# A change to a kernel

A Trainium2 kernel in Tile for eight cores. Each change is traced through the code before it is run; then its result is given, and at the end why.

## The inputs

From the reference program:

~~~python
D_MODEL = 2048
BATCH = 1
SEQ = 256
DEPTH = 2
CHUNK = 64
Q_BLOCK = 128
EPS = 1e-6
M_HEADS = 4
M_DQK = 128
M_DV = 256
F_HEADS = 8
F_DH = 128
G_HEADS = 4
G_DK = 256
G_DV = 512
G_RANK = 16
G_TAU = 16.0
D_FF = 5632
CONV_W = 3
N_EVEN = (DEPTH + 1) // 2
N_ODD = DEPTH // 2
EVEN_SIZES = (M_HEADS * M_DQK, M_HEADS * M_DQK, M_HEADS * M_DV, M_HEADS * M_DV, 2 * M_HEADS,
              F_HEADS * F_DH, F_HEADS * F_DH, F_HEADS * F_DH, F_HEADS)
EVEN_IN = sum(EVEN_SIZES)
EVEN_OUT = M_HEADS * M_DV + F_HEADS * F_DH
ODD_SIZES = (G_HEADS * G_DK, G_HEADS * G_DK, G_HEADS * G_DV, G_HEADS * G_DV, G_RANK)
ODD_IN = sum(ODD_SIZES)
ODD_OUT = G_HEADS * G_DV
kernel_name = "hybrid_mlstm_fox_gla_convffn_block"
~~~

The reference program's inputs, by name, type and shape, before any split over the cores:

~~~text
x: bfloat16 [1, 256, 2048]
c: bfloat16 [1, 2048]
ada_w: bfloat16 [2, 2048, 12288]
ada_b: bfloat16 [2, 12288]
norm_w: bfloat16 [2, 4, 2048]
even_in_w: bfloat16 [1, 2048, 6160]
m_gate_b: bfloat16 [1, 8]
m_norm_w: bfloat16 [1, 1024]
fox_f_b: bfloat16 [1, 8]
even_out_w: bfloat16 [1, 2048, 2048]
odd_in_w: bfloat16 [1, 2048, 6160]
gla_a_w2: bfloat16 [1, 16, 1024]
gla_a_b: bfloat16 [1, 1024]
gla_norm_w: bfloat16 [1, 2048]
odd_out_w: bfloat16 [1, 2048, 2048]
ffn_in_w: bfloat16 [2, 2048, 11264]
ffn_conv_w: bfloat16 [2, 3, 1, 11264]
ffn_conv_b: bfloat16 [2, 11264]
ffn_out_w: bfloat16 [2, 5632, 2048]
~~~

## The kernel

This version passes the check below. Parts that the changes do not touch are left out, as marked.

~~~python
from contextlib import ExitStack
import concourse.bass as bass
from concourse import mybir
BF = mybir.dt.bfloat16
F32 = mybir.dt.float32
I32 = mybir.dt.int32
AF = mybir.ActivationFunctionType
ALU = mybir.AluOpType
AX = mybir.AxisListType
ET = mybir.EngineType
GROUPS = [list(range(8))]
EPS = 1e-6
P = 128
TB = 128
NT = 16
RING_W = 4
RING_V = 16
NEG = -1.0e30
BIG = 1.0e30
MMT = 1.06
def input_shard_spec():
    return {}
class Order:
    def __init__(self):
        self.now = 0.0
        self.free = {"pe": 0.0, "dve": 0.0, None: 0.0}
        self.gens = []
        self.held = {"at": 0, "mm": 0, "st": 0}
    def add(self, gen, ready=0.0, prio=0, eng="pe"):
        self.gens.append([gen, ready, prio, eng])
    def room(self, tag):
        return self.held[tag] < (1 if tag == "st" else 2)
    def use(self, eng, t):
        self.free[eng] = max(self.free[eng], self.now) + t
    def run(self):
        while self.gens:
            g = min(self.gens, key=lambda s: (max(s[1], self.free[s[3]]), s[2], s[1]))
            self.now = max(g[1], self.free[g[3]])
            try:
                step = next(g[0])
            except StopIteration:
                self.gens.remove(g)
                continue
            cost, lat, prio = step[:3]
            if cost and g[3]:
                self.free[g[3]] = self.now + cost
            g[1] = self.now + cost + lat
            g[2] = prio
            g[3] = step[3] if len(step) > 3 else "pe"
def kernel(tc, ins, outs):
    nc = tc.nc
    with tc.manual_schedule(engines={ET.PE, ET.Activation, ET.DVE, ET.SP}):
        build(tc, nc, ins, outs)
def build(tc, nc, ins, outs):
# ... lines 55 to 57 left out
    hd = pid // 2
    od = Order()
    ready = set()
    st = ExitStack()
    with st:
# ... lines 63 to 72 left out
        V, S, T, G = nc.vector, nc.scalar, nc.tensor, nc.gpsimd
# ... lines 74 to 76 left out
        def after(i, prev):
            tc.add_manual_dep(
                i.ins, prev.ins.name,
                mybir.DependencyInfo(mybir.DependencyClass.Sync, mybir.DependencyReason.DATA),
                reason="pace the weight stream")
        dma_clock = [2.0]
        def load(dst, src, us):
            np = 4 if us > 2.0 else 2 if us > 1.3 else 1
            n = dst.shape[1] // np
            for p in range(np):
                sl = slice(p * n, (p + 1) * n)
                i = nc.sync.dma_start(out=dst[:, sl], in_=src[:, sl])
                if gate:
                    after(i, gate.pop())
# ... lines 91 to 98 left out
        def chunk(shape, src, name, us=None):
            n = 2 * P
            for d in shape[1:]:
                n *= d
            if n <= 4096 * P:
                t = ring_v.tile(shape, BF, tag="v", name=name)
            else:
                t = ring_w.tile(shape, BF, tag="w%d" % (n // P), name=name)
            load(t[:], src, us or n / 0.315e6)
            return t, dma_clock[0] + 1.0
        def wait_for(*chunks):
            t = max(c[1] for c in chunks)
            return max(0.0, t - od.now)
        crow = cst.tile([P, 16], BF, name="crow")
        nc.sync.dma_start(out=crow[:], in_=ins["c"][0, :].rearrange("(j p) -> p j", p=P))
        xr = [act.tile([P, 2048], BF, tag="A", name="xr") for _ in range(2)]
        load(xr[0][:], ins["x"][0, 0:TB, :], 1.6)
        ada = ins["ada_w"]
        def ada_chunks(l, off, n, kk, name):
            return [chunk([P, kk, n], ada[l, P * kk * k:P * kk * (k + 1), bass.ds(off, n)].rearrange("(j p) c -> p j c", p=P), name)
                    for k in range(16 // kk)]
        w_a0a = ada_chunks(0, pid * 512, 512, 4, "wa0")
        load(xr[1][:], ins["x"][0, TB:2 * TB, :], 1.6)
        xo = [act.tile([NT, 2048], BF, tag="C", name="xo") for _ in range(2)]
        ew = ins["even_in_w"]
        def cols(w, off, n, rows=slice(None)):
            return w[0, rows, bass.ds(off, n)].rearrange("(j p) c -> p j c", p=P)
        w_g = cst.tile([P, 16, 8], BF, name="w_g")
# ... lines 127 to 129 left out
        wfo5 = cst.tile([P, 2048], BF, name="wfo5")
        w_gat = cst.tile([P, 16, 16], BF, name="w_ga")
        aw2 = cst.tile([16, 256], BF, name="aw2")
        def load_tail(l):
            load(wfo5[0:64, :], ins["ffn_out_w"][l, bass.ds(pid * 704 + 640, 64), :], 0.8)
        w_ea = w_eb = w_ec = w_v = w_eo = w_a0b = w_fi = w_a0c = w_fo = w_a1a = w_a1b = w_ga = w_oq = w_ok = w_ov = w_or = w_oo = cr = None
        def load_conv():
            nonlocal cr
            cr = act.tile([8, 1408 + P], BF, tag="C", name="cr")
            for l in range(2):
                for part in range(2):
                    nc.gpsimd.dma_start(out=cr[4 * l:4 * l + 3, 704 * part:704 * part + 704], in_=ins["ffn_conv_w"][l, :, 0, bass.ds(pid * 704 + 5632 * part, 704)])
                    nc.gpsimd.dma_start(out=cr[4 * l + 3:4 * l + 4, 704 * part:704 * part + 704], in_=ins["ffn_conv_b"][l:l + 1, bass.ds(pid * 704 + 5632 * part, 704)])
# ... lines 143 to 150 left out
            def load_ffn_in(l):
                return [[[chunk([P, 8, n], ins["ffn_in_w"][l, r, bass.ds(pid * 704 + 5632 * part + off, n)].rearrange("(j p) c -> p j c", p=P), "wf")
                          for part in range(2)] for r in half_rows] for off, n in ((0, 384), (384, 320))]
            def load_ffn_out(l):
                res = [chunk([P, 2048], ins["ffn_out_w"][l, bass.ds(pid * 704 + k * P, P), :], "wfo") for k in range(5)]
                if l == 0:
                    load_tail(l)
                return res + [(wfo5, dma_clock[0] + 1.0)]
# ... lines 159 to 169 left out
            def ocols(off):
                return [chunk([P, 8, 256], cols(ow, off, 256, r), "wo") for r in half_rows]
# ... lines 172 to 179 left out
        S.preload_act_table_set("natural_log_exp_and_others")
        def tri(dst, src, keep_upper, fill):
            G.affine_select(out=dst, in_=src, pattern=[[1 if keep_upper else -1, P]], compare_op=ALU.is_ge,
                            fill=fill, base=0, channel_multiplier=-1 if keep_upper else 1)
        one_f = cst.tile([P, P], F32, name="one_f")
        V.memset(one_f[:], 1.0)
        ident_f = cst.tile([P, P], F32, name="ident_f")
        upper = cst.tile([P, P], F32, name="upper")
        tri(upper[:], one_f[:], True, 0.0)
        tri(ident_f[:], upper[:], False, 0.0)
        zero_f = cst.tile([P, P], F32, name="zero_f")
        V.memset(zero_f[:], 0.0)
        maskd = cst.tile([P, P], F32, name="maskd")
        tri(maskd[:], zero_f[:], False, NEG)
        ident = cst.tile([P, P], BF, name="ident")
        V.tensor_copy(ident[:], ident_f[:])
        nupper = cst.tile([P, P], F32, name="nupper")
        V.tensor_scalar(nupper[:], upper[:], -1.0, None, ALU.mult)
        none_f = cst.tile([P, P], F32, name="none_f")
        V.memset(none_f[:], -1.0)
        nwr = cst.tile([P, P], BF, name="nwr")
        nc.gpsimd.dma_start(out=nwr[:], in_=ins["norm_w"][:, :, :].flatten().rearrange("(r c) -> r c", c=P))
        abr = cst.tile([96, 2, P], BF, name="abr")
        for l in range(2):
            nc.gpsimd.dma_start(out=abr[:, l, :], in_=ins["ada_b"][l, :].rearrange("(r c) -> r c", c=P))
        for hf in range(2):
            nc.gpsimd.dma_start(out=xo[hf][:], in_=ins["x"][0, bass.ds(pid * NT + hf * TB, NT), :])
        mgb = cst.tile([P, 8], BF, name="mgb")
        nc.gpsimd.dma_start(out=mgb[:], in_=ins["m_gate_b"][0:1, :].to_broadcast([P, 8]))
        ffb = cst.tile([P, 8], BF, name="ffb")
        nc.gpsimd.dma_start(out=ffb[:], in_=ins["fox_f_b"][0:1, :].to_broadcast([P, 8]))
        srow = cst.tile([6, P], BF, name="srow")
# ... lines 212 to 215 left out
        m2048 = cst.tile([P, P], BF, name="m2048")
        V.memset(m2048[:], 1.0 / 2048)
        m256 = cst.tile([P, P], BF, name="m256")
        V.memset(m256[:], 1.0 / 256)
        m512 = cst.tile([P, 1], BF, name="m512")
        V.memset(m512[:], 1.0 / 512)
        epsc = cst.tile([P, 1], F32, name="epsc")
        V.memset(epsc[:], EPS)
        rtab = cst.tile([P, 8], F32, name="rtab")
        V.memset(rtab[:, 0:4], 1.0)
        V.memset(rtab[:, 4:8], 0.0)
        QS = 128 ** -0.5
        rl = cst.tile([P, 8], F32, name="rl")
# ... lines 229 to 236 left out
        def ptile(shape, dt=F32, pool=None, tag="at"):
            return (pool or ps_at).tile(shape, dt, tag=tag, name="p%s_%s" % (tag, stage[0]))
        stage = ["init"]
        def bank(tag, prio):
            while not od.room(tag):
                yield 0, 0.1, prio
        def hold(tag):
            od.held[tag] += 1
        def release(tag):
            od.held[tag] -= 1
        def allgather(dst, src, pattern, stream):
            with tc.collective(replica_groups=GROUPS, shared_outs=[dst], sems=1, stream=stream) as cc:
                (recv,) = cc.sems
                n = cc.remote_dma_broadcast_einops(dst, src, remote_sem=recv, repeat=pattern)
                cc.wait_inc(recv, n, acquire=[dst])
        def alltoall(dst, src, stream):
            with tc.collective(replica_groups=GROUPS, shared_outs=[dst], sems=1, stream=stream) as cc:
                (recv,) = cc.sems
                n = cc.remote_dma_broadcast_einops(dst, src, remote_sem=recv, rearrange="R p S f -> S p R f")
                cc.wait_inc(recv, n, acquire=[dst])
        def rsqrt(src, n, fast):
            hold("st")
            y = wk.tile([P, n], F32, tag="rs_y", name="rs_y")
            if fast:
                S.activation(y[:], src, AF.Ln, bias=epsc[:])
                S.activation(y[:], y[:], AF.Exp, scale=-0.5)
                release("st")
                yield 0.25, 0.8, 0, "dve"
                return y
            yield 0.25, 0.15, 0, "dve"
            v = wk.tile([P, n], F32, tag="rs_v", name="rs_v")
            V.tensor_scalar(v[:], src, EPS, None, ALU.add)
            release("st")
            yield 0.08, 0.13, 0, "dve"
            V.tensor_scalar(y[:].bitcast(I32), v[:].bitcast(I32), -0.5, float(0x5F3759DF), ALU.mult, ALU.add)
            yield 0.08, 0.13, 0, "dve"
            t = wk.tile([P, n], F32, tag="rs_t", name="rs_t")
            for _ in range(2):
                V.scalar_tensor_tensor(t[:], y[:], -0.5, y[:], ALU.mult, ALU.mult)
                yield 0.09, 0.13, 0, "dve"
                V.tensor_tensor(t[:], t[:], v[:], ALU.mult)
                yield 0.09, 0.13, 0, "dve"
                V.scalar_tensor_tensor(y[:], t[:], 1.5, y[:], ALU.add, ALU.mult)
                yield 0.09, 0.13, 0, "dve"
            return y
        e = cst.tile([P, 16], F32, name="ce")
        S.activation(e[:], crow[:], AF.Exp, scale=-1.0)
        V.tensor_scalar(e[:], e[:], BIG, None, ALU.min)
        S.activation(e[:], e[:], AF.Ln, bias=1.0)
        S.activation(e[:], e[:], AF.Exp, scale=-1.0)
        cond = cst.tile([P, 16], BF, name="cond")
        V.tensor_tensor(cond[:], crow[:], e[:], ALU.mult)
        xm = [None, None]
        xh = [None, None]
        xns = [None, None]
        def prep_x(hf):
            sq = act.tile([P, 2048], BF, tag="B", name="xsq")
            ss = wk.tile([P, 1], F32, name="xss")
            S.activation(sq[:], xr[hf][:], AF.Square, accum_out=ss[:])
            r = wk.tile([P, 1], F32, name="xrs")
            S.activation(r[:], ss[:], AF.Ln, bias=epsc[:], scale=1.0 / 2048)
            S.activation(r[:], r[:], AF.Exp, scale=-0.5)
            xns[hf] = r
        def prep_xn(hf):
            xn = act.tile([P, 2048], BF, tag="B", name="xn")
            V.tensor_scalar(xn[:], xr[hf][:], xns[hf][:], None, ALU.mult)
            xns[hf] = xn
        def prep_xt(hf, xt, g):
            pt = ptile([P, 8, TB], BF)
            for j in range(8):
                T.transpose(pt[:, j, :], xns[hf][:, (8 * g + j) * P:(8 * g + j + 1) * P], ident[:])
            if g == 0:
                V.tensor_copy(xt[:, 8 * g:8 * g + 8, :], pt[:])
            else:
                S.copy(xt[:, 8 * g:8 * g + 8, :], pt[:])
        def prep_own(hf):
            m = cst.tile([P, 16, NT], F32, name="xm%d" % hf)
            pt = ptile([P, 16, NT], BF)
            for j in range(16):
                T.transpose(pt[:, j, :], xo[hf][:, j * P:(j + 1) * P], ident[0:NT, 0:NT])
            V.tensor_copy(m[:], pt[:])
            xm[hf] = m
        def gemv(parts, ntile, name):
            pa = ps_ad.tile([P, 16], F32, tag="ad", name="pad_" + name)
            snd = cst.tile([P, ntile], F32, name=name + "s")
            for chunks, kk, i0, ni in parts:
                for ci, c in enumerate(chunks):
                    w = wait_for(c)
                    if w:
                        yield 0, w, 0
                    for jj in range(kk):
                        k = ci * kk + jj
                        for i in range(ni):
                            T.matmul(pa[:, i0 + i:i0 + i + 1], lhsT=c[0][:, jj, i * P:(i + 1) * P], rhs=cond[:, k:k + 1],
                                     start=(k == 0 and i0 == 0 and i == 0),
                                     stop=(k == 15 and i0 + i == ntile - 1))
                    yield 0.027 * kk * ni, 0, 0
            i = V.tensor_copy(snd[:], pa[:, 0:ntile])
            if name == "mod0a":
                gate.append(i)
                load_rest()
            rcv = cst.tile([P, 8, ntile], F32, name=name + "r")
            allgather(rcv[:], snd[:], "R p f -> S p R f", "mod")
            yield 0, 5.0, 0
            return rcv
        nw = cst.tile([P, P], F32, name="nw")
        ab = cst.tile([P, 2, 96], F32, name="ab")
        def affine(sc, nwcol, name):
            t = cst.tile([P, 16], F32, name=name)
            V.scalar_tensor_tensor(t[:], sc, 1.0, nw[:, nwcol:nwcol + 16], ALU.add, ALU.mult)
            return t[:]
        def gatew(g, nwcol, name):
            t = cst.tile([P, 16], F32, name=name)
            V.tensor_tensor(t[:], g, nw[:, nwcol:nwcol + 16], ALU.mult)
            return t[:]
        def biased(rcv, l, m0, nm, i0, ni, name):
            t = cst.tile([P, 16 * nm], F32, name=name)
            V.tensor_tensor(t[:].rearrange("p (a b) -> p a b", a=8), rcv[:, :, i0:i0 + ni],
                            ab[:, l, 16 * m0:16 * (m0 + nm)].rearrange("p (a b) -> p a b", a=8), ALU.add)
            return t
        M = {}
        prm = cst.tile([P, 6], F32, name="prm")
        weff = cst.tile([P, 2], F32, name="weff")
        gbias = cst.tile([P, 2], F32, name="gbias")
        cw = cst.tile([P, 11, 8], F32, name="cw")
        pm = cst.tile([8, P], F32, name="pm")
        def params_a():
            pt = ptile([P, P], BF)
            T.transpose(pt[:], nwr[:], ident[:])
            V.tensor_copy(nw[:], pt[:])
            pt = ptile([P, 2, 96], BF)
            for l in range(2):
                T.transpose(pt[:, l, :], abr[:, l, :], ident[0:96, 0:96])
            V.tensor_copy(ab[:], pt[:])
            gb2 = cst.tile([P, 2], F32, name="gb2")
            V.tensor_copy(gbias[:, 0:1], mgb[:, bass.ds(q4, 1)])
            V.tensor_copy(gbias[:, 1:2], mgb[:, bass.ds(q4 + 4, 1)])
            V.tensor_copy(gb2[:], ffb[:, bass.ds(q4 * 2, 2)])
            V.tensor_scalar(gb2[:], gb2[:], fx, None, ALU.mult)
            V.scalar_tensor_tensor(gbias[:], gbias[:], ml, gb2[:], ALU.mult, ALU.add)
        def params_b():
            pt = ptile([P, 6], BF)
            T.transpose(pt[:], srow[:], ident[0:6, 0:6])
            V.tensor_copy(prm[:], pt[:])
            V.tensor_scalar(weff[:], prm[:, 0:2], -1.0, ml, ALU.add, ALU.mult)
            V.tensor_scalar(weff[:], weff[:], 1.0, None, ALU.add)
        def params_c():
            V.tensor_copy(cr[:, 1408:1472], cr[:, 640:704])
            V.tensor_copy(cr[:, 1472:1536], cr[:, 1344:1408])
            pt = ptile([P, 11, 8], BF)
            for c in range(11):
                off = c * P if c < 5 else (704 + (c - 5) * P if c < 10 else 1408)
                T.transpose(pt[:, c, :], cr[:, off:off + P], ident[0:8, 0:8])
            V.tensor_copy(cw[:], pt[:])
            ptab = cst.tile([8, 4], F32, name="ptab")
            V.tensor_reduce(ptab[:], ident_f[0:8, 0:8].rearrange("p (a b) -> p a b", b=2), AX.X, ALU.add)
            V.tensor_copy(pm[:], ptab[:, bass.ds(hd, 1)].to_broadcast([8, P]))
        BULK = "bulk"
        def mmv(ap, rhs):
            return ap if len(rhs.shape) == 2 else ap.rearrange("p (a b) -> p a b", b=NT)
        def project(out, wsel, rhs):
            for j in range(16):
                T.matmul(mmv(out, rhs[j]), lhsT=wsel(j), rhs=rhs[j], start=(j == 0), stop=(j == 15))
                if j == 7:
                    yield MMT / 2, 0, BULK
        flip = [0]
        def evac(dst, src):
            flip[0] ^= 1
            if flip[0]:
                V.tensor_copy(dst, src)
            else:
                S.copy(dst, src)
        def outproj(ws, ys, hf, mid=None):
            src = act.tile([P, 8, 16, NT], BF, tag="A", name="a2as")
            pos = []
            def group(g):
                po = ptile([P, 4, TB], F32, ps_yo, "yo")
                for jj in range(4):
                    f = 4 * g + jj
                    for i, (w, y) in enumerate(zip(ws, ys)):
                        T.matmul(po[:, jj, :], lhsT=w[0][:, f * P:(f + 1) * P], rhs=y, start=(i == 0), stop=(i == len(ws) - 1))
                pos.append(po[:].rearrange("p j (s t) -> p s j t", t=NT))
                return 4 * len(ws) * 0.067
            def drain(g, rr):
                dst = src[:, :, 4 * g:4 * g + 4, :]
                if rr is None:
                    evac(dst, pos[g])
                else:
                    V.tensor_tensor(dst, pos[g], rr[:].rearrange("p (s t) -> p s t", t=NT).unsqueeze(2).to_broadcast([P, 8, 4, NT]), ALU.mult)
            rr = None
            if mid:
# ... lines 428 to 435 left out
                drain(3, rr)
            else:
                for g in range(4):
                    t = group(g)
                    drain(g, rr)
                    yield t, 0, 0
            rcv = act.tile([P, 8, 256], BF, tag="C", name="a2ar")
            alltoall(rcv[:], src[:].rearrange("p s j t -> p s (j t)"), "h%d" % hf)
            yield 0, 4.2 + (0.7 if mid else 0.0) + (1.0 if od.now < 150 else 0.0), 0
            return rcv
        def bc_t(col):
            return col.unsqueeze(2).to_broadcast([P, 16, NT])
        def bc_j(row):
            return row.unsqueeze(1).to_broadcast([P, 16, NT])
        def sumsq(sq):
            pss = ptile([P, NT], F32, ps_st, "st")
            for j in range(16):
                T.matmul(pss[:], lhsT=m2048[:], rhs=sq[:, j, :], start=(j == 0), stop=(j == 15))
            return pss
        def residual(rcv, hf, gw, fast, last=False):
            while gw not in M:
                yield 0, 0.3, 0
            yield from bank("st", 0)
            py = ptile([P, 256], F32, ps_st, "st")
            for r in range(8):
                T.matmul(py[:], lhsT=ident[:], rhs=rcv[:, r, :], start=(r == 0), stop=(r == 7))
            y = py[:].rearrange("p (j t) -> p j t", t=NT)
            sq = wk.tile([P, 16, NT], BF, name="sq")
            S.activation(sq[:], y, AF.Square)
            yg = wk.tile([P, 16, NT], F32, tag="M", name="yg")
            V.tensor_tensor(yg[:], y, bc_t(M[gw]), ALU.mult)
            od.use("dve", 0.34)
            yield 1.06, 0.8, 0
            yield from bank("st", 0)
            pss = sumsq(sq)
            r = yield from rsqrt(pss[:], NT, fast)
            V.tensor_tensor(yg[:], yg[:], bc_j(r[:]), ALU.mult)
            yield 0.34, 0.13, 0, "dve"
            if last:
                fb = wk.tile([P, 16, NT], BF, tag="sq", name="fb")
# ... lines 476 to 478 left out
            V.tensor_tensor(xm[hf][:], xm[hf][:], yg[:], ALU.add)
            yield 0.34, 0.13, 0, "dve"
        def renorm(hf, a, sh, fast):
            while a not in M:
                yield 0, 0.3, 0
            sq = wk.tile([P, 16, NT], BF, name="sq")
            S.activation(sq[:], xm[hf][:], AF.Square)
            xa = wk.tile([P, 16, NT], F32, tag="xa", name="xa")
            V.tensor_tensor(xa[:], xm[hf][:], bc_t(M[a]), ALU.mult)
            yield 0.34, 0.2, 0
            yield from bank("st", 0)
            pss = sumsq(sq)
            r = yield from rsqrt(pss[:], NT, fast)
            V.tensor_tensor(xa[:], xa[:], bc_j(r[:]), ALU.mult)
            yield 0.34, 0.13, 0, "dve"
            hs = act.tile([P, 16, NT], BF, name="hs")
            V.tensor_tensor(hs[:], xa[:], bc_t(M[sh]), ALU.add)
            hr = act.tile([P, 8, 16, NT], BF, tag="B", name="hr")
# ... lines 497 to 499 left out
        def rhs_g(t):
            return [t[:, :, j, :] for j in range(16)]
        kT = cst.tile([P, 2, 256], BF, name="kT")
        vtok = cst.tile([P, 2, 256], BF, name="vtok")
        bm = [cst.tile([P, 2, TB], F32, name="bmA"), cst.tile([P, 2, 256], F32, name="bmB")]
        lf = cst.tile([P, 2, 2], F32, name="lf")
        def even(hf, h):
            sl = slice(hf * TB, (hf + 1) * TB)
            ns = (hf + 1) * TB
            D = "dve"
            done = set()
            w = wait_for(w_g)
            if w:
                yield 0, w, BULK
            yield from bank("at", BULK)
            pz = ptile([P, 12])
            hold("at")
            for j in range(16):
                T.matmul(pz[:, 0:8], lhsT=h[:, j, :], rhs=w_g[0][:, j, :], start=(j == 0), stop=(j == 15))
            ii = wk.tile([P, 1], F32, name="ii")
            def gates():
                z = wk.tile([P, 2], F32, name="z")
                c0 = q4 * (role + 1)
                V.tensor_tensor(z[:, 0:1], pz[:, bass.ds(c0, 1)], gbias[:, 0:1], ALU.add)
                V.tensor_tensor(z[:, 1:2], pz[:, bass.ds(q4 * (role + 1) + 4 - role * 3, 1)], gbias[:, 1:2], ALU.add)
                release("at")
                az = wk.tile([P, 2], F32, name="az")
                S.activation(az[:], z[:], AF.Abs)
# ... lines 528 to 530 left out
                ls = wk.tile([P, 2], F32, name="ls")
                V.scalar_tensor_tensor(ls[:], z[:], 0.0, az[:], ALU.min, ALU.subtract)
                V.tensor_tensor(ii[:], z[:, 0:1], ml, ALU.mult)
                dl = wk.tile([P, 1], F32, name="dl")
# ... lines 535 to 538 left out
                done.add("gates")
            od.add(gates(), od.now + 0.5 + 0.2, 0.4, D)
            yield 0.5, wait_for(*w_ea), BULK
            yield from bank("mm", BULK)
            pa = ptile([P, 2, TB], F32, ps_mm, "mm")
            hold("mm")
            for s in range(2):
                yield from project(pa[:, s, :], lambda j: w_ea[j // 8][0][:, j % 8, s * P:(s + 1) * P], h)
                if s == 0:
                    yield MMT / 2, 0, BULK
            tq = wk.tile([P, 2, TB], F32, tag="tq", name="tq")
            og = wk.tile([P, 2, TB], F32, tag="og", name="og")
            def outgate():
                V.tensor_scalar(tq[:], pa[:], fxq, None, ALU.mult)
                S.activation(og[:], pa[:], AF.Exp, scale=nml)
                release("mm")
                yield 0.3, 0.6, 0.5, D
                V.tensor_scalar(og[:], og[:], BIG, ml, ALU.min, ALU.mult)
# ... lines 557 to 562 left out
                yield 0.34, 0, 0.5, D
            od.add(outgate(), od.now + MMT / 2 + 0.2, 0.4, D)
            yield MMT / 2, 0, BULK
            while "gates" not in done:
                yield 0, 0.1, BULK
            yield from bank("at", BULK)
            pbf = ptile([P, 2 * TB + 2])
            hold("at")
            pb = pbf[:, 0:2 * TB].rearrange("p (s t) -> p s t", s=2)
            pf = pbf[:, 2 * TB:2 * TB + 2]
# ... lines 573 to 581 left out
            Fc = wk.tile([P, 2], F32, name="Fc")
            def bias_rows():
                V.tensor_tensor(bm[hf][:, :, ns - TB:ns], pb, maskd[:].unsqueeze(1).to_broadcast([P, 2, P]), ALU.add)
                if hf == 0:
                    S.copy(bm[1][:, :, 0:TB], pb)
                V.tensor_copy(Fc[:], pf)
                release("at")
                yield 0.45, 0, 0.4, D
            od.add(bias_rows(), od.now + 0.3, 0.4, D)
            yield 0.1 + 0.1 * hf, wait_for(w_eb), BULK
            yield from bank("mm", BULK)
            pq2 = ptile([P, 2, TB], F32, ps_mm, "mm")
            hold("mm")
            yield from project(pq2[:, 0, :], lambda j: w_eb[0][:, j, :], h)
            yield MMT / 2, wait_for(w_ec), BULK
            yield from project(pq2[:, 1, :], lambda j: w_ec[0][:, j, :], h)
            qT = wk.tile([P, 2, TB], BF, name="qT")
            def qk():
                V.scalar_tensor_tensor(qT[:], pq2[:, 0:1, :].to_broadcast([P, 2, TB]), mlq, tq[:], ALU.mult, ALU.add)
                tk = wk.tile([P, TB], F32, tag="tmp", name="tk")
                V.tensor_scalar(tk[:], pq2[:, 0, :], fx, None, ALU.mult)
                yield 0.6, 0.13, 0.3, D
                V.scalar_tensor_tensor(kT[:, 0, sl], pq2[:, 1, :], ml, tk[:], ALU.mult, ALU.add)
                S.copy(kT[:, 1, sl], pq2[:, 1, :])
                release("mm")
                yield 0.26, 0.3, 0.3, D
                done.add("qk")
            od.add(qk(), od.now + MMT / 2 + 0.2, 0.3, D)
            yield MMT / 2, wait_for(*w_v), BULK
            yield from bank("mm", BULK)
            pv = ptile([P, 256], F32, ps_mm, "mm")
            for j in range(16):
                T.matmul(pv[:], lhsT=h[:, j, :], rhs=w_v[j // 8][0][:, j % 8, :], start=(j == 0), stop=(j == 15))
                if j in (3, 7, 11):
                    yield 0.52, 0, BULK
            S.copy(vtok[:, hf, :], pv[:])
            yield 0.52, 0, 0
            while "qk" not in done:
                yield 0, 0.1, 0
            yield from bank("at", 0)
            pq = ptile([P, 2, 256])
            hold("at")
            for s in range(2):
                T.matmul(pq[:, s, 0:ns], lhsT=qT[:, s, :], rhs=kT[:, s, 0:ns], start=True, stop=True)
            yield 0.25, 0.25, 0, D
            L = wk.tile([P, 2, 256], F32, tag="L", name="L")
            V.scalar_tensor_tensor(L[:, :, 0:ns], pq[:, :, 0:ns], fx, bm[hf][:], ALU.mult, ALU.add)
            Mt = wk.tile([P, 2, 256], F32, tag="M", name="M")
            S.activation(Mt[:, :, 0:ns], pq[:, :, 0:ns], AF.Identity, scale=ml, bias=fx)
            release("at")
            yield 0.4 + 0.27 * hf, 0.13, 0, D
            mx = wk.tile([P, 8], F32, name="mx")
# ... lines 634 to 636 left out
            W = wk.tile([P, 2, 256], F32, tag="W", name="W")
            for s in range(2):
                S.activation(W[:, s, 0:ns], L[:, s, 0:ns], AF.Exp, bias=mx[:, 2 + s:3 + s])
            eg = wk.tile([P, 2], F32, name="eg")
# ... lines 641 to 653 left out
            sn = wk.tile([P, 2, 256], BF, name="sn")
            for s in range(2):
                V.tensor_scalar(sn[:, s, 0:ns], W[:, s, 0:ns], mx[:, 6 + s:7 + s], None, ALU.mult)
            yield 0.26 + 0.2 * hf, 0.15, 0
            yield from bank("at", 0)
            ptr = ptile([P, 2, 256], BF)
            hold("at")
# ... lines 661 to 664 left out
            sT = wk.tile([P, 2, 256], BF, name="sT")
# ... lines 666 to 669 left out
            ph = ptile([P, 2, TB])
            hold("at")
            for s in range(2):
                for b in range(hf + 1):
                    T.matmul(ph[:, s, :], lhsT=vtok[:, b, s * P:(s + 1) * P], rhs=sT[:, s, b * TB:(b + 1) * TB], start=(b == 0), stop=(b == hf))
            yield 0.2 + 0.13 * hf, 0.2, 0, D
            y = wk.tile([P, 2, TB], BF, name="ymix")
            V.tensor_tensor(y[:], ph[:], og[:], ALU.mult)
            sq = wk.tile([P, 2, TB], BF, name="hsq")
            S.activation(sq[:], ph[:], AF.Square)
            release("at")
            yield 0.34, 0.25, 0
            yield from bank("st", 0)
            pn = ptile([P, TB], F32, ps_st, "st")
            for s in range(2):
                T.matmul(pn[:], lhsT=m256[:], rhs=sq[:, s, :], start=(s == 0), stop=(s == 1))
            rr = wk.tile([P, TB], F32, name="rr")
# ... lines 687 to 689 left out
            def norm():
                yield 0, 0, 0
                return rr
            return y, norm()
        Sb = cst.tile([P, 2, 256], BF, name="Sb")
        ats = [cst.tile([P, TB], BF, name="ats%d" % i) for i in range(2)]
# ... lines 696 to 699 left out
        def odd(hf, hr):
            rhs = rhs_g(hr)
            D = "dve"
            done = set()
            w = wait_for(w_ga)
            if w:
                yield 0, w, BULK
            yield from bank("at", BULK)
            pg = ptile([16, TB], F32)
            yield from project(pg[:], lambda j: w_ga[0][:, j, :], rhs)
            ga = wk.tile([16, TB], BF, name="ga")
            S.copy(ga[:], pg[:])
            hc = act.tile([P, 16, TB], BF, tag="A", name="hc")
            hv = hc[:].rearrange("p j (r t) -> p r j t", t=NT)
            def copy_h():
                for g in range(4):
                    V.tensor_copy(hv[:, 2 * g:2 * g + 2], hr[:, 2 * g:2 * g + 2])
                    yield 0.3, 0, 0.7, D
            yield MMT / 2, wait_for(*w_oq), BULK
            def qkproj(wt, dst, scale):
                yield from bank("mm", BULK)
                pp = ptile([P, 2, TB], F32, ps_mm, "mm")
                hold("mm")
                for t in range(2):
                    yield from project(pp[:, t, :], lambda j: wt[j // 8][0][:, j % 8, t * P:(t + 1) * P], rhs)
                    if t == 0:
                        yield MMT / 2, 0, BULK
                S.activation(dst[:], pp[:], AF.Copy, scale=scale)
                release("mm")
            yield from bank("at", BULK)
            pz = ptile([P, 2, TB])
            hold("at")
            for t in range(2):
                T.matmul(pz[:, t, :], lhsT=aw2[:, t * P:(t + 1) * P], rhs=ga[:], start=True, stop=True)
            qT = wk.tile([P, 2, TB], BF, tag="qT", name="oqT")
            k_T = wk.tile([P, 2, TB], BF, name="okT")
            q1 = wk.tile([P, 2, TB], BF, tag="sn", name="q1")
            k1 = wk.tile([P, 2, TB], BF, tag="sT", name="k1")
            x2 = wk.tile([P, 2, TB], BF, name="x2")
            x3 = wk.tile([P, 2, TB], BF, name="x3")
            IT = 1.0 / 16.0
            def decay():
                z = wk.tile([P, 2, TB], F32, tag="L", name="oz")
                V.tensor_tensor(z[:], pz[:], abg.unsqueeze(2).to_broadcast([P, 2, TB]), ALU.add)
                release("at")
                az = wk.tile([P, 2, TB], F32, tag="W", name="oaz")
                S.activation(az[:], z[:], AF.Abs)
# ... lines 747 to 751 left out
                cum = wk.tile([P, 2, TB], F32, tag="M", name="cum")
# ... lines 753 to 755 left out
                d1 = wk.tile([P, 4, 64], F32, tag="tq", name="d1")
# ... lines 757 to 760 left out
                e1 = wk.tile([P, 2, TB], BF, name="e1")
                e2 = wk.tile([P, 2, TB], BF, name="e2")
# ... lines 763 to 766 left out
                d2 = wk.tile([P, 2, TB], F32, tag="xa", name="d2")
# ... lines 768 to 770 left out
                e3 = wk.tile([P, 2, TB], BF, name="e3")
                S.activation(e3[:], d2[:], AF.Exp, scale=IT)
                e4 = wk.tile([P, 2, TB], BF, name="e4")
                yield 0.34, 0, 0.4, D
                if hf == 0:
                    d3 = wk.tile([P, 2, TB], F32, tag="tq", name="d3")
                    V.tensor_tensor(d3[:], cum[:], cum[:, :, 127:128].to_broadcast([P, 2, TB]), ALU.subtract)
                    S.activation(e4[:], d3[:], AF.Exp, scale=-IT)
                    yield 0.34, 0, 0.4, D
                else:
                    S.activation(e4[:], cum[:], AF.Exp, scale=IT)
                while "qk" not in done:
# ... lines 783 to 789 left out
                yield 0.26, 0, 0.4, D
                V.tensor_tensor(x3[:], k_T[:] if hf == 0 else qT[:], e4[:], ALU.mult)
                yield 0.2, 0.1, 0.4, D
                done.add("x")
            od.add(decay(), od.now + 0.2 + 0.2, 0.4, D)
            od.add(copy_h(), od.now + 2.0, 0.7, D)
            yield from qkproj(w_oq, qT, 1.0 / 16.0)
            yield MMT / 2 + 0.2, wait_for(*w_ok), BULK
# ... lines 798 to 800 left out
            yield 0, wait_for(*w_or), BULK
            yield from bank("mm", BULK)
            pr = ptile([P, 2, TB], F32, ps_mm, "mm")
            hold("mm")
            for s in range(2):
                yield from project(pr[:, s, :], lambda j: w_or[j // 8][0][:, j % 8, s * P:(s + 1) * P], rhs)
                if s == 0:
                    yield MMT / 2, 0, BULK
            gg = wk.tile([P, 2, TB], F32, tag="og", name="gg")
            def outgate():
                eo = wk.tile([P, 2, TB], F32, tag="W", name="eo")
                S.activation(eo[:], pr[:], AF.Exp, scale=-1.0)
                prs = wk.tile([P, 2, TB], F32, tag="L", name="prs")
                S.copy(prs[:], pr[:])
                release("mm")
                yield 0, 0.6, 0.5, D
                V.tensor_scalar(eo[:], eo[:], BIG, None, ALU.min)
# ... lines 818 to 820 left out
                for s in range(2):
                    V.scalar_tensor_tensor(gg[:, s, :], prs[:, s, :], gnw[:, s:s + 1], eo[:, s, :], ALU.mult, ALU.mult)
                    yield 0.26, 0, 0.5, D
            od.add(outgate(), od.now + MMT / 2 + 0.2, 0.5, None)
            yield MMT / 2, 0, BULK
            while "x" not in done:
                yield 0, 0.1, BULK
            while od.held["at"]:
                yield 0, 0.1, BULK
            pa = ptile([P, TB])
            hold("at")
            if hf == 0:
                hold("at")
            for u in range(2):
                for t in range(2):
# ... lines 836 to 840 left out
            k3 = cst.tile([P, 256], BF, name="k3") if hf == 0 else None
            pk = ptile([P, 256], BF) if hf == 0 else None
            if hf == 0:
                for t in range(2):
                    T.transpose(pk[:, t * P:(t + 1) * P], x3[:, t, :], ident[:])
            def masked():
                V.tensor_tensor(at[0:64, :], pa[0:64, :], upper[0:64, :], ALU.mult)
                V.tensor_tensor(at[64:128, 64:128], pa[64:128, 64:128], upper[64:128, 64:128], ALU.mult)
                release("at")
                yield 0.35, 0, 0.4, D
                if hf == 0:
                    V.tensor_copy(k3[:], pk[:])
                    release("at")
                    yield 0.3, 0, 0.4, D
                done.add("at")
            od.add(masked(), od.now + 0.5 + 0.2, 0.4, D)
            yield 0.5, wait_for(*w_ov), BULK
            yield from bank("mm", BULK)
            pv = ptile([P, 256], F32, ps_mm, "mm")
            for j in range(16):
# ... lines 861 to 863 left out
            vt = wk.tile([P, 256], BF, name="ovt")
            S.copy(vt[:], pv[:])
            yield 0.52, 0.5, 0
            while "at" not in done:
                yield 0, 0.1, 0
            yield from bank("at", 0)
            po = ptile([P, 2, TB])
            hold("at")
            for s in range(2):
                T.matmul(po[:, s, :], lhsT=vt[:, s * P:(s + 1) * P], rhs=at[:], start=True, stop=(hf == 0))
# ... lines 874 to 876 left out
            sq = wk.tile([P, 2, TB], BF, name="hsq")
            S.activation(sq[:], po[:], AF.Square)
            y = wk.tile([P, 2, TB], BF, name="ymix")
            if hf == 0:
                yield from bank("at", 0)
                pS = ptile([P, 2, 256])
                for t in range(2):
                    T.matmul(pS[:, t, :], lhsT=k3[:, t * P:(t + 1) * P], rhs=vt[:], start=True, stop=True)
                S.copy(Sb[:], pS[:])
                ready.add("state")
            def gated():
                V.tensor_tensor(y[:], gg[:], po[:], ALU.mult)
                release("at")
                yield 0.34, 0, 0.3, D
            od.add(gated(), od.now + 0.5, 0.3, D)
            yield 0.4 + (0.2 if hf == 0 else 0.1), 0.3, 0
            yield from bank("st", 0)
            pn = ptile([1, TB], F32, ps_st, "st")
            for s in range(2):
                T.matmul(pn[:], lhsT=m512[:], rhs=sq[:, s, :], start=(s == 0), stop=(s == 1))
            sn = wk.tile([1, TB], F32, tag="tmp", name="ssn")
            V.tensor_copy(sn[:], pn[:])
            sr = wk.tile([8, TB], F32, tag="tmp", name="ssr")
            allgather(sr[:], sn[:], "R p f -> S (R p) f", "h%d" % hf)
            def norm():
                yield 0, 2.5, 0
                yield from bank("st", 0)
                pq = ptile([P, TB], F32, ps_st, "st")
                T.matmul(pq[:], lhsT=pm[:], rhs=sr[:], start=True, stop=True)
                rr = wk.tile([P, TB], F32, name="rr")
                S.activation(rr[:], pq[:], AF.Ln, bias=epsc[:])
                S.activation(rr[:], rr[:], AF.Exp, scale=-0.5)
                yield 0.3, 0.6, 0
                return rr
            yield 0.15, 0.3 + wait_for(*w_oo), 0
            return y, norm()
        uu = cst.tile([P, 11, 258], BF, name="uu")
        V.memset(uu[:, :, 0:2], 0.0)
        mTs = [cst.tile([P, 6, TB], BF, name="mT%d" % i) for i in range(2)]
        for i in range(2):
            V.memset(mTs[i][64:128, 5, :], 0.0)
        def activate(l, hf, c, pu, done):
            t0 = hf * TB
            mT = mTs[hf]
            D = "dve"
            def u(k, i):
                return uu[:, k, t0 + i:t0 + i + TB]
            def w(k, i):
                return cw[:, k, 4 * l + i:4 * l + i + 1]
            release("mm")
            if c < 5:
                S.copy(uu[:, c:c + 6:5, t0 + 2:t0 + 2 + TB], pu[:])
                ka, kg = c, c + 5
                g = wk.tile([P, TB], F32, tag="cvg", name="cvg")
                S.activation(g[:], pu[:, 1, :], AF.Identity, scale=w(kg, 2), bias=w(kg, 3))
                a = wk.tile([P, TB], F32, tag="cva", name="cva")
# ... lines 933 to 939 left out
                ge = wk.tile([P, TB], BF, name="ge")
                S.activation(ge[:], g[:], AF.Gelu_apprx_tanh)
                yield 0.26, 0, 0.9, D
                av = wk.tile([P, TB], BF, name="av")
# ... lines 944 to 947 left out
            else:
                S.copy(uu[:, 10, t0 + 2:t0 + 2 + TB], pu[:, 0, :])
                a = wk.tile([P, TB], F32, tag="cva", name="cva")
                S.activation(a[:], pu[:, 0, :], AF.Identity, scale=w(10, 2), bias=w(10, 3))
# ... lines 952 to 955 left out
                ge = wk.tile([P, TB], F32, tag="cvg", name="gem")
# ... lines 957 to 963 left out
        def ffn(l, hf, hr):
# ... lines 965 to 969 left out
            for c in range(6):
                g = c // 3
                w = wait_for(*[k for r in wi[g] for k in r])
                if w:
                    yield 0, w, BULK
                yield from bank("mm", BULK)
                pu = ptile([P, 2, TB], F32, ps_mm, "mm")
                hold("mm")
                if c < 5:
                    for part in range(2):
                        yield from project(pu[:, part, :], lambda j: wi[g][j // 8][part][0][:, j % 8, (c - 3 * g) * P:(c - 3 * g + 1) * P], rhs)
                        if part == 0:
                            yield MMT / 2, 0, BULK
                else:
                    for j in range(16):
                        for part in range(2):
                            o = 64 * part
                            T.matmul(mmv(pu[o:o + 64, 0, :], rhs[j]), lhsT=wi[1][j // 8][part][0][:, j % 8, 256:320], rhs=rhs[j],
                                     start=(j == 0), stop=(j == 15), tile_position=(0, o))
                        if j == 7:
                            yield MMT / 2, 0, BULK
                od.add(activate(l, hf, c, pu, done), od.now + MMT / 2 + 0.1, 0.9, None)
                yield MMT / 2, 0, BULK
            while len(done) < 6:
                yield 0, 0.2, 0.8
            w = wait_for(*w_fo[l])
            yield 0, max(0.3, w), 0.8
            return [mTs[hf][:, c, :] for c in range(6)]
        def store(hf, fb):
            fs = act.tile([NT, 2048], BF, tag="A", name="fs")
            yield from bank("at", 0)
            for g in range(2):
                pt = ptile([NT, 8, P], BF)
                for j in range(8):
                    T.transpose(pt[:, j, :], fb[:, 8 * g + j, :], ident[:])
                evac(fs[:, 1024 * g:1024 * g + 1024], pt[:].rearrange("p a b -> p (a b)"))
            fo = act.tile([P, 2048], BF, tag="C", name="fo")
            allgather(fo[:], fs[:], "R p f -> S (R p) f", "h%d" % hf)
            yield 1.2, 3.0, 0
            nc.sync.dma_start(out=outs[0][0, hf * TB:(hf + 1) * TB, :], in_=fo[:])
        STAGES = ["E0", "E1", "F00", "F01", "O0", "O1", "F10", "F11"]
        def half(hf):
            stage[0] = "E%d" % hf
            h = act.tile([P, 16, TB], BF, tag="B", name="h0")
            for j in range(16):
                if j % 3 != 2:
                    V.tensor_scalar(h[:, j, :], xh[hf][:, j, :], M["a_m0"][:, j:j + 1], M["sh_m0"][:, j:j + 1], ALU.mult, ALU.add)
                else:
                    S.activation(h[:, j, :], xh[hf][:, j, :], AF.Identity, bias=M["sh_m0"][:, j:j + 1], scale=M["a_m0"][:, j:j + 1])
            yield 0, 3.0, 1.0
            def named(gen, name):
                while True:
                    stage[0] = name
                    try:
                        v = next(gen)
                    except StopIteration as s:
                        return s.value
                    if v[2] is BULK:
                        v = (v[0], v[1], 1.0 + 0.1 * STAGES.index(name)) + v[3:]
                    yield v
            h = [h[:, j, :] for j in range(16)]
            y, mid = yield from named(even(hf, h_wrap(h)), "E%d" % hf)
            ready.add("E%d" % hf)
            rc = yield from named(outproj(w_eo, [y[:, 0, :], y[:, 1, :]], hf, mid), "E%d" % hf)
            yield from named(residual(rc, hf, "gw_m0", hf == 0), "E%d" % hf)
            hr = yield from named(renorm(hf, "a_f0", "sh_f0", hf == 0), "E%d" % hf)
            while hf == 1 and "F00" not in ready:
                yield 0, 0.3, 1.0
            ys = yield from named(ffn(0, hf, hr), "F0%d" % hf)
            ready.add("F0%d" % hf)
            rc = yield from named(outproj(w_fo[0], ys, hf), "F0%d" % hf)
            if hf == 1:
                load_tail(1)
            yield from named(residual(rc, hf, "gw_f0", hf == 1), "F0%d" % hf)
            hr = yield from named(renorm(hf, "a_m1", "sh_m1", hf == 1), "F0%d" % hf)
            while hf == 1 and "state" not in ready:
                yield 0, 0.3, 1.0
            y, mid = yield from named(odd(hf, hr), "O%d" % hf)
            rc = yield from named(outproj(w_oo, [y[:, 0, :], y[:, 1, :]], hf, mid), "O%d" % hf)
            yield from named(residual(rc, hf, "gw_m1", hf == 0), "O%d" % hf)
            hr = yield from named(renorm(hf, "a_f1", "sh_f1", hf == 0), "O%d" % hf)
            while hf == 1 and "F10" not in ready:
                yield 0, 0.3, 1.0
            ys = yield from named(ffn(1, hf, hr), "F1%d" % hf)
            ready.add("F1%d" % hf)
            rc = yield from named(outproj(w_fo[1], ys, hf), "F1%d" % hf)
            fb = yield from named(residual(rc, hf, "gw_f1", hf == 1, True), "F1%d" % hf)
            yield from named(store(hf, fb), "F1%d" % hf)
        class h_wrap(list):
            def __getitem__(self, k):
                return list.__getitem__(self, k[1]) if isinstance(k, tuple) else list.__getitem__(self, k)
        def modulations():
            rcv = yield from gemv([(w_a0b, 2, 0, 6)], 6, "mod0b")
            mod = biased(rcv, 0, 2, 3, 0, 6, "mod0bm")
            M["gw_m0"] = gatew(mod[:, 0:16], 16, "gw_m0")
            M["sh_f0"] = mod[:, 16:32]
            M["a_f0"] = affine(mod[:, 32:48], 32, "a_f0")
            rcv = yield from gemv([(w_a0c, 8, 0, 2), (w_a1a, 4, 2, 4)], 6, "mod0c")
            modc = biased(rcv, 0, 5, 1, 0, 2, "mod0cm")
            M["gw_f0"] = gatew(modc[:], 48, "gw_f0")
            moda = biased(rcv, 1, 0, 2, 2, 4, "mod1am")
            M["sh_m1"] = moda[:, 0:16]
            M["a_m1"] = affine(moda[:, 16:32], 64, "a_m1")
            rcv = yield from gemv([(w_a1b, 2, 0, 8)], 8, "mod1b")
            mod = biased(rcv, 1, 2, 4, 0, 8, "mod1bm")
            M["gw_m1"] = gatew(mod[:, 0:16], 80, "gw_m1")
            M["sh_f1"] = mod[:, 16:32]
            M["a_f1"] = affine(mod[:, 32:48], 96, "a_f1")
            M["gw_f1"] = gatew(mod[:, 48:64], 112, "gw_f1")
        def startup():
            prep_x(0)
            prep_xn(0)
            rcv = None
            g = gemv([(w_a0a, 4, 0, 4)], 4, "mod0a")
            while True:
                try:
                    v = next(g)
                except StopIteration as e:
                    rcv = e.value
                    break
                if v[1] >= 5.0:
                    xt = act.tile([P, 16, TB], BF, tag="A", name="xt")
                    prep_xt(0, xt, 0)
                    prep_xt(0, xt, 1)
                    xh[0] = xt
                    params_a()
                yield v
            mod = biased(rcv, 0, 0, 2, 0, 4, "mod0am")
            M["sh_m0"] = mod[:, 0:16]
            M["a_m0"] = affine(mod[:, 16:32], 0, "a_m0")
            od.add(half(0), od.now + 0.5, 0)
            od.add(second(), od.now + 0.6, 0, None)
            od.add(modulations(), od.now + 8.0, 0)
            yield 0, 4.0, 0.5
            yield from bank("at", 0.5)
            params_b()
            ready.add("weff")
            yield 0.1, 5.0, 1
            yield from bank("at", 1)
            prep_own(0)
            load_conv()
            yield 0, 24.0, 1
            yield from bank("at", 1)
            params_c()
        def second():
            prep_x(1)
            yield 0, 3.0, 0.5, "dve"
            prep_xn(1)
            yield 0.7, 0.3, 1.05
            xt = act.tile([P, 16, TB], BF, tag="A", name="xt")
            for g in range(2):
                yield from bank("at", 1.05)
                prep_xt(1, xt, g)
                yield 0.9, 0, 1.05
            xh[1] = xt
            yield from bank("at", 0.5)
            prep_own(1)
            yield 0.5, 0.8, 0.5
            yield from half(1)
        od.add(startup(), 4.0, 0)
        od.run()
~~~

## The check

Each version is built for the chip and then run in the instruction-level simulator with its race detector on. The run must end, and the outputs must be finite and agree with the reference within bounds. A version can fail by a data race, a semaphore race, a deadlock, NaN or inf, wrong values, a read of memory that it has not written, or a refusal by the build. The simulator fills memory that was never written with NaN and refuses most reads of bytes that still belong to an earlier tile. Tile gives a tile its slot at its first write; tiles of one tag take their slots in the order in which the code first writes them, while other ready work may be reordered; a deadlock over slots is found when the kernel is built. The race detector takes semaphore waits and drains, with what follows from them, as order. Queue order serves between TensorE's matmuls and transposes, except in the row-tile case below; on another engine it does not order a compute instruction's write after an earlier compute instruction's read, whatever the distance. It also counts as data races, when nothing orders them, two engines on one PSUM bank and 32-partition quadrant, reads included; two matmuls from different row tiles of one tiling mode into one bank and quadrant; and two Pool instructions in which different Q7 cores both read or both write the same 16 partitions, the cores being counted from each operand's start partition. A wait on an engine's compute instruction covers its earlier compute instructions. Most reads of SBUF or PSUM bytes last written under another tensor's name are refused, padding included.

## Change 1, to the kernel above

~~~diff
--- before.py
+++ after.py
@@ -301,14 +301,11 @@
             xn = act.tile([P, 2048], BF, tag="B", name="xn")
             V.tensor_scalar(xn[:], xr[hf][:], xns[hf][:], None, ALU.mult)
             xns[hf] = xn
-        def prep_xt(hf, xt, g):
+        def prep_xt(hf, g):
             pt = ptile([P, 8, TB], BF)
             for j in range(8):
                 T.transpose(pt[:, j, :], xns[hf][:, (8 * g + j) * P:(8 * g + j + 1) * P], ident[:])
-            if g == 0:
-                V.tensor_copy(xt[:, 8 * g:8 * g + 8, :], pt[:])
-            else:
-                S.copy(xt[:, 8 * g:8 * g + 8, :], pt[:])
+            return pt
         def prep_own(hf):
             m = cst.tile([P, 16, NT], F32, name="xm%d" % hf)
             pt = ptile([P, 16, NT], BF)
@@ -1014,9 +1011,13 @@
             for j in range(16):
                 if j % 3 != 2:
                     V.tensor_scalar(h[:, j, :], xh[hf][:, j, :], M["a_m0"][:, j:j + 1], M["sh_m0"][:, j:j + 1], ALU.mult, ALU.add)
+                    if hf:
+                        yield 0.23, 0, 0.45, "dve"
                 else:
                     S.activation(h[:, j, :], xh[hf][:, j, :], AF.Identity, bias=M["sh_m0"][:, j:j + 1], scale=M["a_m0"][:, j:j + 1])
-            yield 0, 3.0, 1.0
+            if hf == 0:
+                od.use("dve", 2.6)
+            yield 0, 0.3 if hf else 2.6, 1.0 + 0.1 * hf
             def named(gen, name):
                 while True:
                     stage[0] = name
@@ -1089,8 +1090,8 @@
                     break
                 if v[1] >= 5.0:
                     xt = act.tile([P, 16, TB], BF, tag="A", name="xt")
-                    prep_xt(0, xt, 0)
-                    prep_xt(0, xt, 1)
+                    V.tensor_copy(xt[:, 0:8, :], prep_xt(0, 0)[:])
+                    S.copy(xt[:, 8:16, :], prep_xt(0, 1)[:])
                     xh[0] = xt
                     params_a()
                 yield v
@@ -1104,27 +1105,37 @@
             yield from bank("at", 0.5)
             params_b()
             ready.add("weff")
-            yield 0.1, 5.0, 1
-            yield from bank("at", 1)
-            prep_own(0)
+            yield 0.1, 10.0, 1
+            for i in range(2):
+                yield from bank("at", 1)
+                prep_own(i)
+                yield 0.5, 3.0, 1
             load_conv()
             yield 0, 24.0, 1
             yield from bank("at", 1)
             params_c()
         def second():
             prep_x(1)
-            yield 0, 3.0, 0.5, "dve"
+            yield 0, 4.4, 0.45, "dve"
             prep_xn(1)
             yield 0.7, 0.3, 1.05
             xt = act.tile([P, 16, TB], BF, tag="A", name="xt")
             for g in range(2):
                 yield from bank("at", 1.05)
-                prep_xt(1, xt, g)
-                yield 0.9, 0, 1.05
+                pt = prep_xt(1, g)
+                hold("at")
+                yield 0.9, 0.2, 0.45, "dve"
+                for u in range(2):
+                    src, dst = pt[:, 4 * u:4 * u + 4, :], xt[:, 8 * g + 4 * u:8 * g + 4 * u + 4, :]
+                    if g == 0:
+                        V.tensor_copy(dst, src)
+                        yield 0.33, 0, 0.45, "dve"
+                    else:
+                        S.copy(dst, src)
+                        yield 0, 0.5, 0.45, "dve"
+                release("at")
+                yield 0, 0, 1.05
             xh[1] = xt
-            yield from bank("at", 0.5)
-            prep_own(1)
-            yield 0.5, 0.8, 0.5
             yield from half(1)
         od.add(startup(), 4.0, 0)
         od.run()
~~~

### Trace

1. Hunks in order.
 - `prep_xt(hf, g)` loses its copies and returns the PSUM tile `pt`, `[128, 8, 128]` bf16.
 - `half` yields on "dve" between the writes of `h` when hf is 1. For hf 0 it books 2.6 of DVE time and yields 2.6 instead of 3.0.
 - `startup` evacuates both `prep_xt(0, g)` tiles itself.
 - `startup` waits 10.0 instead of 5.0 after `params_b`, then runs `prep_own(0)` and `prep_own(1)` with 3.5 after each. Only then come `load_conv()`, 24.0, and `params_c()`.
 - `second` waits 4.4, holds an "at" bank over the split evacuation, and loses `prep_own(1)`.

2. The returned PSUM tile. One partition takes 8·128·2 = 2048 bytes, which is one bank. Eight transposes fill it with unit step and even runs, so each bf16 pair is an aligned word. The evacuating engines are DVE for g=0 and ACT for g=1, and each bank has a single reader after PE. The slices `pt[:, 0:4]` and `pt[:, 4:8]` cover all eight blocks. The destinations are `xt` blocks 0–3 and 4–7 for g=0, then 8–11 and 12–15 for g=1, so all sixteen are written before `xh[1] = xt`. `half(1)` is entered only after that.

3. Can `pt` be overtaken in its slot? `hold("at")` raises `held["at"]` to at least 1 before the yield, and `room` admits others only below 2. Another generator may hold the second bank; a third must spin in `bank`. After g=0, `release("at")` follows the last read, and g=1 asks `bank` again. No generator inside this hold waits for a flag, so the hold always ends. In `startup`, the transposes for g=0 and their copy precede the tile for g=1, so nothing stays open across a yield there.

4. The `h` loop for hf=1. j=0 and j=1 go to DVE with a yield of 0.23 each, j=2 to ACT without one; a middle trip, j=7, is DVE, j=8 ACT, and j=15 (15 % 3 = 0) DVE. All sixteen `h[:, j, :]` are written before `even` is entered. `M["a_m0"]` was set before `second` was added. Yields alter only the order in which other code is written.

5. Tag "C" and the moved owners. `xo[0]`, `xo[1]` are written at the start and read by `prep_own(0)` and `prep_own(1)`. `cr` comes after both now, so neither is still awaited when `cr` is written. `a2ar` of half 0 may be written before or after `cr`. That reversal is harmless: either `xo` slot is already read out, or its reading transposes stand ahead in PE order. `xm[1]` is read in `residual(…, 1, …)`, far later than `prep_own(1)`.

6. `cw` is the remaining place. Its only printed writer is `V.tensor_copy(cw[:], pt[:])` in `params_c`. Its readers are in `activate`, at once on entry for c=0: `S.activation(g[:], pu[:, 1, :], AF.Identity, scale=w(kg, 2), bias=w(kg, 3))`. What forces the writer to be emitted first? `params_c` adds nothing to `ready` or `M`, and `startup` adds only "weff". The flags tested in `half` before F00 are for hf=1 only. Nothing printed sets a flag that the left-out opening of `ffn` could test. The order rests on the clock of `Order`.

7. The writer's clock, counted from the end of "mod0a" (T0). Before: 4.0 + 0.1 + 5.0 + 24.0 = 33.1. After: 4.0 + 0.1 + 10.0 = 14.1 for `prep_own(0)`, 17.6 for `prep_own(1)`, 21.1 for `load_conv`, 45.1 for `params_c`. PE occupancy and the `bank("at", 1)` spins can only add to this.

8. The reader's clock, from the printed costs of half 0.
 - Start 0.5, `h` 2.6, gates 0.5, `pa` 2.12, bias 0.1, `pq2` 2.12, `pv` 2.08: about 10.0.
 - Scores, softmax, transposes, `ph`, norm, with some left-out steps: about 5, to 15.
 - `outproj`: four groups of 8·0.067, about 2.1 plus the norm, to 18; then 4.2 + 0.7 + 1.0 = 5.9, to 24.
 - `residual`: 1.86 + 1.05 + 0.47 + 0.47, to 28. `renorm`: 0.54 + 1.05 + 0.47, to 30, plus its left-out gather, near 5, to 35.
 - First `pu` in `ffn` 2.12, then `activate` 0.1 later: about 37.

9. Can a wait push the reader past 45? The weights: `wa0` ends near 10.3 on the DMA clock, so T0 is near 16.7. At `chunk`'s default rate, `n / 0.315e6`, even weights of 4 MB come to 13.3, `w_a0b` 10, the first `wf` group 10. In the order of the declared names, that group lands near 46, or T0+30; it does not bind. `gw_m0` needs `w_a0b` plus 5.0, near T0+25, about when `residual` asks. Contention with E1 projections, `gemv` steps and the new DVE yields at priority 0.45 may add 3 to 6, giving about 40 to 43. The left-out steps of `renorm`, `even` and `outproj` keep this from being exact, but the margin that was about +4 or more becomes about −2 or worse.

10. Consequence if the reader comes first. The ScalarE instruction is written before any write of `cw`, so the dependency tracker has no earlier writer to order it after. Its scale and bias are bytes that nothing has written. That is a read of unwritten memory, met before any NaN reaches an output.

11. Weighing. The PSUM hold, the split copies, the `h` loop and the "C" order close on printed lines. The 12.0 slip of `params_c` has no guard, and the estimate places the first `activate` of F00 ahead of it, with several microseconds of doubt from left-out costs. The forecast is a likely read of never-written `cw`; if contention is larger than estimated, the version would pass.

Verdict before the run: it reads memory that it has not written, or goes out of bounds (chance of passing: 45 in 100).

### Result

The version read memory that it had not written, or went out of bounds.

~~~text
concourse.bass_interp.WorkerFailure: Worker process crashed during simulation: 1 (exit code 1), 2 (exit code 1), 3 (exit code 1), 4 (exit code 1), 5 (exit code 1), 6 (exit code 1), 7 (exit code 1), 8 (exit code 1)
Worker 1 raised RuntimeError: Attempt to read data for sbuf tensor cw_226 (id: 45) accessed memory that's uninitialized
(The other workers' errors are in this exception's `raised`, and on stderr.)
~~~

## Trying a fix

Steps 6 to 10 found this: `cw_226`, reported uninitialized by worker 1, is `cw`, read by `activate` before `params_c` writes it. A repair needs a flag ahead of `ffn` and the 12.0 taken back, since delaying F00 alone could upset the weight rings' order.

~~~diff
--- before.py
+++ after.py
@@ -1035,5 +1035,5 @@
             yield from named(residual(rc, hf, "gw_m0", hf == 0), "E%d" % hf)
             hr = yield from named(renorm(hf, "a_f0", "sh_f0", hf == 0), "E%d" % hf)
-            while hf == 1 and "F00" not in ready:
+            while "cw" not in ready or (hf == 1 and "F00" not in ready):
                 yield 0, 0.3, 1.0
             ys = yield from named(ffn(0, hf, hr), "F0%d" % hf)
@@ -1112,7 +1112,8 @@
                 yield 0.5, 3.0, 1
             load_conv()
-            yield 0, 24.0, 1
+            yield 0, 12.0, 1
             yield from bank("at", 1)
             params_c()
+            ready.add("cw")
         def second():
             prep_x(1)
~~~

Every `activate` is now written after `params_c`, because `ffn` cannot be entered without the flag. The awaited generator waits only for time and an "at" bank, whose holders never wait for this flag, so the loop ends. `params_c` returns to about 33.1, as in the passing version. The remaining risk is a slot deadlock or another reordering that the first error hid, from the moved `prep_own` and the new "dve" yields; this seems smaller. Chance of passing: 81 in 100.

The patched version passed the check.

The pass confirms that `cw` is now written before it is read; the patched version was not run on a chip. The flag cures the fault. The text before the patch says "A repair needs a flag ahead of `ffn` and the 12.0 taken back"; no run shows that both are needed, and the worry about the rings guesses at left-out lines. Neither hunk was tested alone. The patch gives up half of the 24.0 between `load_conv` and `params_c`.

## Why change 1 failed

The fault follows from the order in which the kernel's code emits its instructions: the write of `cw` has to be emitted before its readers, since Tile makes a read wait only for a write already in the program. Before the change no printed flag protected these lines, only the clock of `Order`, with `params_c` due at 33.1.

A chip would be harmed too: the code gives ScalarE scales and biases from bytes not yet written, so the convolution would be wrong. Chip: not run.

The trace in hindsight. The decisive work is steps 6 to 10. The recount of step 7 (33.1, 14.1, 17.6, 21.1, 45.1) agrees.

Step 6 is wrong in one clause: `startup` adds not only "weff" but also `M["sh_m0"]` and `M["a_m0"]`. Both are set before `half(0)` is added, so neither orders `params_c` and the step's conclusion stands. Steps 8 and 9 rested on left-out lines: the gather in `renorm` "near 5", the hidden parts of `even` and `outproj`, and the weight order taken from the declared names.

The result settles the open doubt of step 11: contention did not delay the reader past the writer. It does not show by how much. The pass of the patched version does not date the first reader either, because its flag holds F00 back whatever the clock says. That pass fits the trace's judgement that the PSUM hold, the split copies, the `h` loop and the "C" order close; the trace named no second fault and none showed.

To carry over. When a change moves or delays a setup step in a kernel whose generators are interleaved by a modelled clock, add up the new emission time of each table's only writer and compare it with the first reader's. Look for a flag that forces the order, because a read emitted before any write has no writer to wait for.
